# A change to a kernel

A Trainium2 kernel in raw Bass. Each change is traced through the code before it is run; then its result is given, and at the end why.

## The inputs

From the reference program:

~~~python
D_MODEL = 1024
BATCH = 1
SEQ = 512
DEPTH = 1
SB_HEADS = 8
SB_HEAD_DIM = 64
SB_WIDTH = SB_HEADS * SB_HEAD_DIM
SB_BLOCK = 128
GLA_HEADS = 4
GLA_DK = 64
GLA_DV = 128
GLA_KW = GLA_HEADS * GLA_DK
GLA_VW = GLA_HEADS * GLA_DV
GLA_RANK = 16
GLA_TAU = 16.0
GLA_CHUNK = 64
D_FF = 2816
CONV_WIDTH = 3
EPS = 1e-6
IN_SIZES = (SB_WIDTH, SB_WIDTH, SB_WIDTH,
            GLA_KW, GLA_KW, GLA_VW, GLA_VW,
            GLA_RANK,
            D_MODEL, D_MODEL)
IN_TOTAL = sum(IN_SIZES)
DEPTH_2 = 2
N_MIXERS = 2
N_A_LAYERS = (DEPTH_2 + 1) // 2
N_B_LAYERS = DEPTH_2 // 2
CHUNK = 128
GATE_WIDTH = D_MODEL
GATE_GROUPS = 8
GATE_GROUP_DIM = GATE_WIDTH // GATE_GROUPS
WINDOW_DILATIONS = ((128, 1), (512, 4), (2048, 16))
N_DIL_GROUPS = len(WINDOW_DILATIONS)
ATT_HEADS = 8
HEAD_DIM = 64
ATT_WIDTH = ATT_HEADS * HEAD_DIM
N_BUCKETS = 32
MAX_EXACT = N_BUCKETS // 2
REL_MAX_DISTANCE = max(w for w, _ in WINDOW_DILATIONS)
D_FF_2 = 4 * D_MODEL
NEG_INF = -1e30
def setup_inputs(seed=0):
    out = dict(first_inputs(seed))
    for name, value in second_inputs(seed + 1).items():
        if name != "x":
            out[name + "_2"] = value
    return out
def setup_inputs(seed=0):
    import zlib
    import numpy as np
    out = dict(_drawn_inputs(seed))
    spreads = {}
    factors = {'b_gate': 8.0,
     'b_alpha': 2.968,
     'gla_norm_g': 6.777,
     'norm_ffn_g': 3.176,
     'conv_b': 8.0,
     'a_ln_g_2': 2.889,
     'a_ln_b_2': 7.053}
    for name, (base, spread) in spreads.items():
        noise = np.random.default_rng([zlib.crc32(name.encode()), seed]).standard_normal(out[name].shape)
        drawn = base * np.exp(spread * noise) if base else spread * noise
        out[name] = __import__('jax').numpy.asarray(drawn.astype(out[name].dtype))
    for name, factor in factors.items():
        out[name] = (out[name] * factor).astype(out[name].dtype)
    return out
~~~

## The kernel

This version passes the check below. Parts that the changes do not touch are left out, as marked.

~~~python
import math
from contextlib import ExitStack
import numpy as np
import concourse.bass as bass
from concourse import mybir
F32 = mybir.dt.float32
F32R = mybir.dt.float32r
ALU = mybir.AluOpType
ACT = mybir.ActivationFunctionType
AX = mybir.AxisListType.X
P = 128
T = 512
D = 1024
KD = D // P
EPS = 1e-6
NT = T // P
FF = 2816
KF = FF // P
FF2 = 4096
SLOTS = 4
# ... lines 21 to 31 left out
GLA_PLAN = [("decay", 0), ("q", 0), ("cumulate", 0), ("k", 0), ("va", 0), ("scale", 0), ("vb", 0), ("gate", 0),
            ("turn", 0), ("gate", 1), ("states", 0), ("gate", 2), ("q", 1), ("outputs", 0), ("k", 1), ("norms", 0),
            ("decay", 1), ("va", 1), ("cumulate", 1), ("vb", 1), ("scale", 1), ("gate", 3), ("turn", 1),
# ... lines 35 to 38 left out
STREAM = [("ga", 1), ("gla", N_GLA), ("sb", N_SB), ("branch", 8), ("wout", 8), ("ffin", 2 * KF), ("ffout", 3 * KD),
          ("cgv", 8), ("cgu", 8), ("cgout", 8),
          ("up00", 16), ("down00", 16), ("up01", 16), ("down01", 16),
          ("dil", 36), ("dilout", 4),
          ("up10", 16), ("down10", 16), ("up11", 16), ("down11", 16)]
U0 = {}
NU = 0
for _name, _n in STREAM:
    U0[_name] = NU
    NU += _n
A0 = {}
NA = 0
for _name, _n in [("ga", 1), ("gla", N_GLA), ("sb", N_SB), ("branch", 16), ("wout", 8), ("ffin", 2 * KF), ("ffout", 8),
                  ("cgu", 8), ("cgout", 8), ("up00", 16), ("down00", 8), ("up01", 16), ("down01", 8),
                  ("dil", 36), ("dilout", 16), ("up10", 16), ("down10", 8), ("up11", 16), ("down11", 8)]:
    A0[_name] = NA
    NA += _n
X_SPLITS = ["wout", "final1", "cgout", "down01", "dilout"]
SQUARES = ["start", "wout", "ffout", "final1", "cgout", "down01", "dilout", "down11"]
X0 = {n: KD * (i + 1) for i, n in enumerate(X_SPLITS)}
S0 = {n: KD * i for i, n in enumerate(SQUARES)}
# ... lines 60 to 66 stand in the diff
G_MIX, G_FFN, G_FIN, G_MIX2, G_MLP2, G_FIN2, G_BG = 0, 1, 2, 3, 5, 7, 8
C_CONV = 80
# ... lines 69 to 74 stand in the diff
DEN, NMAX, ROW = 2 * DH, 2 * DH + 2, 2 * DH + 4
TICKS, LAG_T, LAG_V = 4, 2, 4
STEPS = 64
STEP_AT = {}
for _p in range(4):
    for _s in range(8):
# ... lines 81 to 90 left out
def at(base, i=None, step=0):
    return base if i is None else i * step + base
class Chain:
    def __init__(self, eng, sem):
        self.eng, self.sem, self.n, self.i, self.step = eng, sem, 0, None, 0
    def __call__(self, ins):
        self.n += 1
        ins.then_inc(self.sem, 1)
        self.eng.wait_ge(self.sem, at(self.n, self.i, self.step))
    def loop(self, i, step):
        self.i, self.step, self.first = i, step, self.n
# ... lines 102 to 105 left out
def build(nc, wst, xT, prm, cst, wup, wsT, bs, lngb, rb, onehot, fdram, out, upto=None):
    es = ExitStack()
    with es:
        def sb(name, shape, dt=F32, st=es):
            return st.enter_context(nc.sbuf_tensor(name, shape, dt))
# ... lines 111 to 116 left out
        xhi = sb("xhi", [P, KD, T], F32R)
        xlo = sb("xlo", [P, KD, T], F32R)
        par = sb("par", [P, NP])
        con = sb("con", [P, 4, P])
        ident, ones = con[:, 0, :], con[:, 3, :]
        trir = sb("trir", [P, 2, P], F32R)
        rbc = sb("rbc", [P, T])
# ... lines 124 to 127 left out
        rtok = sb("rtok", [P, NT])
        PS = es.enter_context(nc.psum_tensor("ps", [P, 8 * T], F32))
        def bank(b, n=1):
            return PS[:, b * T:(b + n) * T]
        with ExitStack() as m1:
# ... lines 133 to 148 left out
            with ExitStack() as m:
                sqk = sb("sqk", [P, 4, T], F32R, m)
                svf = sb("svf", [P, T], F32, m)
                svp = sb("svp", [P, 2, 2, NT, P], F32R, m)
# ... lines 153 to 156 left out
            with ExitStack() as m:
                yf = sb("yf", [P, 2, T], F32, m)
                yr = sb("yr", [P, 2, KD, T], F32R, m)
        with ExitStack() as m:
            hid = sb("hid", [P, 2, KF, T], F32R, m)
            apad = sb("apad", [P, T + 2], F32, m)
            cv = sb("cv", [P, 2, T], F32, m)
            gl = sb("gl", [P, 2, T], F32, m)
            gs = sb("gs", [P, T], F32, m)
        with ExitStack() as m:
            wsr = sb("wsr", [P, 2, KD, P], F32R, m)
            wsf = sb("wsf", [P, KD, P], F32, m)
            bsb = sb("bsb", [P, KD, P], F32, m)
# ... lines 170 to 180 stand in the diff
            ms = sb("ms", [P, 2, T], F32, m)
        with ExitStack() as m:
            oA = sb("oA", [P, NT, 4, ROW], F32, m)
            oB = sb("oB", [P, NT, 4, ROW], F32, m)
            oP = sb("oP", [P, NT, 4, ROW], F32, m)
# ... lines 186 to 190 left out
            cAB = sb("cAB", [P, 4, NT, 4, 2], F32, m)
            sb("behind_mlp", [P, 36 * T - 3 * NT * 4 * ROW - 23 * T - NT * 32], F32, m)
# ... lines 193 to 200 left out
        def out_pair(j):
            return (xhi[:, 0, :], xlo[:, 0, :]) if j == 2 else (orr[j][:, 0, :], orr[j][:, 1, :])
        def weigh(eng, p):
            return [eng.tensor_tensor(o, o, cAB[:, k, :, p, :].unsqueeze(3).to_broadcast([P, NT, 2, DH]), ALU.mult)
                    for k, o in ((k, tile[:, :, p, 0:DEN].rearrange("p t (x d) -> p t x d", d=DH)) for k, tile in ((1, oA), (2, oP)))]
        def hl(tile, k):
            return tile[:, 0, k, :], tile[:, 1, k, :]
# ... lines 208 to 210 left out
        s_unit = sem("unit_multiplied")
# ... lines 212 to 214 left out
        s_free = sem("acc_bank_free")
        s_xhi = sem("x_hi_done")
        s_x = sem("x_split_done")
# ... lines 218 to 221 left out
        s_rb = sem("inverse_rms_done")
        s_r = sem("operand_split_done")
# ... lines 224 to 239 left out
        s_cpe = sem("chunk_gating_multiplied")
        s_cdv = sem("chunk_gating_vector_done")
        s_cac = sem("chunk_gating_gelu_done")
# ... lines 243 to 279 left out
        def mm3(pe, o, w, x, first, done, **kw):
            pe.matmul(o, w[0], x[0], start=first, stop=False, **kw)
            pe.matmul(o, w[1], x[0], start=False, stop=False, **kw)
            return pe.matmul(o, w[0], x[1], start=False, stop=done, **kw)
        @block.sync
        def _(sp):
# ... lines 286 to 289 left out
            with sp.Fori(0, (LIM - 3) // 2, 1) as i:
                for j in range(2):
                    n = 3 + j
                    sp.wait_ge(s_split, at(n - 1, i, 2))
# ... lines 294 to 299 left out
        def _(pe):
            def unit_ready(u, i=None, s=0):
                pe.wait_ge(s_split, at(u + 1, i, s))
            def w_tile(slot, t, n=P):
                return whi[:, slot, t * P:t * P + n], wlo[:, slot, t * P:t * P + n]
            def acc_wait(a, i=None, s=0):
                if a >= 2:
                    pe.wait_ge(s_free, at(a - 1, i, s))
            def x_tile(k):
                return xhi[:, k, :], xlo[:, k, :]
            def dense(u, a, groups, xs, i=None, us=0, as_=0, tick=None):
                flat = [(g, t) for g, ts in enumerate(groups) for t in ts]
                for n, (g, (j, t, k)) in enumerate(flat):
                    if n == 0 or flat[n - 1][1][0] != j:
                        unit_ready(u + j, i, us)
                    first = n == 0 or flat[n - 1][0] != g
                    end = n + 1 == len(flat) or flat[n + 1][0] != g
                    if first:
                        acc_wait(a + g, i, as_)
                    ins = mm3(pe, bank((a + g) % 2), w_tile((u + j) % SLOTS, t), xs(k), first, end)
                    if n + 1 == len(flat) or flat[n + 1][1][0] != j:
                        ins.then_inc(s_unit, 1)
                    if tick and n % 2:
# ... lines 323 to 332 stand in the diff
                pe.matmul(bank(7), ones, ssum[:, :], start=True, stop=True).then_inc(s_nmm, 1)
            pe.wait_ge(s_con, 2)
            pe.wait_ge(s_par, 64)
            norm("start")
            pe.wait_ge(s_x, KD)
            dense(U0["ga"], A0["ga"], full(1), x_tile)
# ... lines 339 to 341 left out
            def turn(p):
                pe.wait_ge(s_free, A0["gla"] + GLA_UNITS.index(("vb", p)) + 1)
                pe.wait_ge(s_gdv, 1 + 13 * p + 3)
                for n, src in enumerate((gt[:, 7, :], gf[:, 2, :], gf[:, 3, :])):
                    for t in range(NT):
                        ins = pe.transpose(bank(2 + n)[:, t * P:(t + 1) * P], src[:, t * P:(t + 1) * P], ident)
                    ins.then_inc(s_gpe, 1)
                for x in range(2):
                    r = slice(64 * x, 64 * x + 64)
                    for t in range(NT):
                        c = slice(t * P, (t + 1) * P)
                        ins = mm3(pe, bank(5 + x)[:, c], (gqk[r, 2, c], gqk[r, 3, c]), (gqk[r, 0, c], gqk[r, 1, c]),
# ... lines 354 to 396 left out
            def branch(n, count):
                if n == 1:
                    pe.wait_ge(s_r, R0["osb"])
# ... lines 400 to 403 left out
            for p in range(4):
# ... lines 405 to 429 left out
                pe.wait_ge(s_free, a + 3)
# ... lines 431 to 451 left out
                for x in range(2):
                    for c in range(NT):
                        ins = mm3(pe, bank(2)[:, c * P:], (svp[:, 0, x, c, :], svp[:, 1, x, c, :]),
                                  (sspr[:, 0, x, CO[c]:CO[c] + T - P * c], sspr[:, 1, x, CO[c]:CO[c] + T - P * c]),
                                  x == 0 and c == 0, True, skip_group_check=True)
                ins.then_inc(s_spe, 1)
                if p < 3:
                    units(SB_V)
# ... lines 460 to 500 stand in the diff
                if g >= 4:
                    pe.wait_ge(s_cdv, g)
                for t in range(NT):
# ... lines 504 to 512 stand in the diff
                for g in range(4):
                    grp = max(0, g - 1)
                    ins = pe.matmul(bank(2 + g // 2)[0:8, (g % 2) * 256:(g % 2) * 256 + 256], ohs[:, 8 * grp:8 * grp + 8],
# ... lines 516 to 537 stand in the diff
                b = bank(2 + n % 2)
                if n % 8 == 0:
                    pe.wait_ge(s_dqk, 2 * (3 * p + (3 if part else 1)))
                if n >= 2:
                    pe.wait_ge(s_dlg, n - 1)
                if part == 0:
                    c = slice(T - (t + 1) * P, T - t * P)
                    k0 = (t - 1) * P if t else 0
                    ins = mm3(pe, b[:, 0:256] if t else b[:, 128:256], (dqk[r, 0, 0, c], dqk[r, 0, 1, c]),
                              (dqk[r, 0, 2, k0:(t + 1) * P], dqk[r, 0, 3, k0:(t + 1) * P]), True, True, skip_group_check=True)
                else:
                    for g in (1, 2):
                        ins = mm3(pe, b[:, 128 * (g - 1):128 * g], (dqk[r, g, 0, 3 - t::4], dqk[r, g, 1, 3 - t::4]),
                                  (dqk[r, g, 2, t::4], dqk[r, g, 3, t::4]), g == 1, True, skip_group_check=True)
                ins.then_inc(s_dlo, 1)
            def turned(n):
# ... lines 554 to 557 left out
                for j in range(0 if part or t else 1, 2):
                    ins = pe.transpose(bank(4 + n % 2)[:, j * P:(j + 1) * P], dp[:, n % 4, j * P:(j + 1) * P], ident)
# ... lines 560 to 581 left out
            def attend(k, q):
                if k and k % 3 == 0 and q == 1:
                    v = k // 3 - 1
                    pe.wait_ge(s_free, A0["dil"] + k)
                    if v:
                        pe.wait_ge(s_dvs, v)
                    for t in range(NT):
                        src = dvf[:, t * P:(t + 1) * P] if v % 3 == 0 else dvf[:, t::4]
                        ins = pe.transpose(bank(7)[:, t * P:(t + 1) * P], src, ident)
                    ins.then_inc(s_dtv, 1)
                n = STEP_AT.get(TICKS * k + q)
                if n is None:
                    return
                if LAG_T <= n < STEPS + LAG_T:
                    turned(n - LAG_T)
                if n >= LAG_V:
                    sums(n - LAG_V)
                if n < STEPS:
                    logits(n)
                if OUT_AT <= n < OUT_AT + KD:
                    m = n - OUT_AT
                    pe.wait_ge(s_r, R0["dilo"] + 3)
                    for k in range(3):
                        u, f = U0["dilout"] + (3 * m + k) // UT, (3 * m + k) % UT
                        if k == 0 or f == 0:
                            unit_ready(u)
                        if k == 0:
                            acc_wait(A0["dilout"] + m)
                        ins = mm3(pe, bank(m % 2), w_tile(u % SLOTS, f), out_pair(k), k == 0, k == 2)
                        if f == UT - 1:
                            ins.then_inc(s_unit, 1)
                    if m < KD - 1:
                        ins.then_inc(s_dop, 1)
                if n == TRANSPOSE_AT:
                    pe.wait_ge(s_pmr, 3)
                    pe.wait_ge(s_free, A0["dil"] + 36)
                    for j in range(2):
                        outputs_turned(j, j)
                if n == TRANSPOSE_AT + 1:
# ... lines 621 to 627 stand in the diff
            outputs_turned(3, 2)
            pe.wait_ge(s_r, R0["up10"])
            u = U0["dilout"] + 3
            unit_ready(u)
            for m in range(KD):
# ... lines 633 to 642 stand in the diff
            def hi(u, i=None, s=0):
                n = u + LOOK
                if n >= NU:
                    return
                act.wait_ge(s_raw[n % 2], at(16 * (n // 2 + 1), i, 8 * s))
                if n >= SLOTS:
                    act.wait_ge(s_unit, at(n - SLOTS + 1, i, s))
                act.activation(whi[:, n % SLOTS, :], raw[:, n % 2, :], ACT.Copy).then_inc(s_hi, 1)
            def x_hi(m, xn, g, sn, i=None, s=0, mi=None):
                hm = h[:, m, :]
                if sn >= 2:
                    act.wait_ge(s_ss, at(sn - 1, i, s))
                if g is not None:
                    act.activation(xhi[:, m, :], hm, ACT.Copy, scale=par[:, 8 * g + m:8 * g + m + 1] if mi is None else
# ... lines 657 to 660 left out
            def rms(name):
                act.wait_ge(s_nmm, N0[name] + 1)
                act.activation(rtmp[:, :], bank(7), ACT.Sqrt, bias=eps[:, 0:1], scale=1.0 / D).then_inc(s_nsq, 1)
            def residual(name, turns, nu, ng, g, first=0):
                u, a, sn = U0[name], A0[name], S0[first]
                step = nu // ng if nu >= ng else 1
                with act.Fori(0, turns, 1) as i:
                    for m in range(ng):
                        for j in range(m * step, (m + 1) * step):
                            hi(u + j, i, nu)
                        act.wait_ge(s_free, at(a + m + 1, i, ng))
# ... lines 672 to 688 left out
            for what, p in GLA_PLAN:
# ... lines 690 to 700 left out
                elif what == "cumulate":
# ... lines 702 to 704 left out
                    act.activation(gt[:, 6, :], gt[:, 3, :], ACT.Exp, scale=1 / TAU).then_inc(s_gac, 1)
                elif what == "norms":
                    for x in range(2):
                        act.wait_ge(s_gpe, E + 11 + x)
                        act.activation(gt[:, x, :], bank(2 + x), ACT.Sqrt, bias=eps[:, 0:1], scale=1.0 / VG).then_inc(s_gac, 1)
            for j in range(3):
                hi(U0["sb"] + j)
            for p in range(4):
# ... lines 713 to 729 left out
                act.wait_ge(s_free, A0["sb"] + SB_PAIR * p + SB_R + 1)
                act.activation(sgr[:, 1, :], sgr[:, 0, :], ACT.Exp, scale=-1.0).then_inc(s_sac, 1)
# ... lines 732 to 741 left out
            act.wait_ge(s_free, A0["branch"])
            for j in range(KD):
                if j:
                    hi(U0["branch"] + j)
# ... lines 746 to 750 left out
            residual("wout", 2, 4, 4, G_FFN, "wout")
            if not run["ffn1"]:
                return
            with act.Fori(0, KF // 2, 1) as i:
                for m in range(2):
                    hi(U0["ffin"] + 2 * m, i, 4)
                    hi(U0["ffin"] + 2 * m + 1, i, 4)
                    act.wait_ge(s_cv, at(m + 1, i, 2))
                    act.activation(gl[:, m, :], cv[:, m, :], ACT.Gelu_apprx_tanh).then_inc(s_ge, 1)
            residual("ffout", 2, 12, 4, None, "ffout")
            if run["cg"]:
                act.dma_start(wsf[:, :, :], wsT).then_inc(s_cld, 16)
                act.dma_start(bsb[:, :, :], bs.partition_broadcast(P)).then_inc(s_cld, 16)
                act.dma_start(lgb[:, :, :], lngb.partition_broadcast(P)).then_inc(s_cld, 16)
            for m in range(KD):
# ... lines 766 to 789 stand in the diff
                    up, dn = f"up{layer}{half}", f"down{layer}{half}"
                    k0 = 32 * layer + 16 * half
                    with act.Fori(0, 4, 1) as i:
                        for m in range(4):
                            hi(U0[up] + m, i, 4)
                            act.wait_ge(s_free, at(A0[up] + m + 1, i, 4))
                            act.activation(ms[:, m % 2, :], mr[:, m % 2, :], ACT.Square).then_inc(s_ms, 1)
                    if half == 0:
                        if layer == 0:
                            act.wait_ge(s_bdv, 2)
                            act.dma_start(fdram, fsb).then_inc(s_fst, 16)
                        with act.Fori(0, 2, 1) as i:
                            for m in range(8):
                                hi(U0[dn] + m, i, 8)
                        if layer == 0:
# ... lines 805 to 808 left out
                    elif layer == 0:
                        residual(dn, 2, 8, 4, g, "down01")
                    else:
                        for m in range(KD):
                            hi(U0[dn] + 2 * m)
                            hi(U0[dn] + 2 * m + 1)
                            act.wait_ge(s_free, A0[dn] + m + 1)
# ... lines 816 to 833 left out
            def attend(k, q):
                n = STEP_AT.get(TICKS * k + q)
                if n is None:
                    return
                if LAG_T <= n < STEPS + LAG_T:
                    m = n - LAG_T
                    c0 = 0 if m % 4 or m // 8 % 2 else 128
                    act.wait_ge(s_dtr, m + 1)
                    if m >= 4:
                        act.wait_ge(s_dpv, m - 3)
                    act.activation(dpt[:, m % 4, 0, c0:], bank(4 + m % 2)[:, c0:256], ACT.Copy).then_inc(s_dhi, 1)
                if n < STEPS:
                    p, part, x, t = step_of(n)
                    o, tt = (oB, 3 - t) if part else (oA, t)
                    c0 = 0 if t or part else 128
                    act.wait_ge(s_dlg, n + 1)
                    if n >= 4:
                        act.wait_ge(s_dtr, n - 3)
                    act.activation(dp[:, n % 4, c0:], dl[:, n % 4, c0:], ACT.Exp, bias=o[:, tt, p, NMAX + x:NMAX + x + 1],
                                   accum_out=o[:, tt, p, DEN + x:DEN + x + 1]).then_inc(s_dac, 1)
                if n == PERMUTE_AT:
                    permute(0, 3)
                if n in OUT_UNITS:
                    hi(U0["dilout"] + OUT_UNITS.index(n))
                if n == MERGE_AT:
                    factors(0, 0, 3)
# ... lines 860 to 867 left out
            for m in range(KD):
                if m == 1:
                    hi(U0["dilout"] + 3)
                act.wait_ge(s_free, A0["dilout"] + KD + m + 1)
# ... lines 872 to 877 left out
        def _(dve):
            chain = Chain(dve, s_dch)
            def lo(u, i=None, s=0):
                n = u + LOOK
                if n >= NU:
                    return
                dve.wait_ge(s_hi, at(n + 1, i, s))
                dve.tensor_tensor(wlo[:, n % SLOTS, :], raw[:, n % 2, :], whi[:, n % SLOTS, :].bitcast(F32),
                                  ALU.subtract).then_inc(s_split, 1)
            def x_lo(m, xn, g, i=None, s=0, mi=None):
                dve.wait_ge(s_xhi, at(xn + 1, i, s))
                gain = par[:, 8 * g + m:8 * g + m + 1] if mi is None else par[:, bass.ds(mi + 8 * g, 1)]
                dve.scalar_tensor_tensor(xlo[:, m, :], h[:, m, :], gain, xhi[:, m, :].bitcast(F32), ALU.mult,
                                         ALU.subtract).then_inc(s_x, 1)
            def inverse_rms(name):
                dve.wait_ge(s_nsq, N0[name] + 1)
                dve.reciprocal(rbc[:, :], rtmp[:, :]).then_inc(s_rb, 1)
                dve.wait_ge(s_rb, N0[name] + 1)
            def split(hi_, lo_, src, sem_=None):
                chain(dve.tensor_copy(hi_, src))
                ins = dve.tensor_tensor(lo_, src, hi_.bitcast(F32), ALU.subtract)
                if sem_ is None:
                    chain(ins)
                else:
                    ins.then_inc(sem_, 1)
            def residual(name, turns, nu, ng, g):
                u, a = U0[name], A0[name]
                step = nu // ng
                with dve.Fori(0, turns, 1) as i:
                    for m in range(ng):
                        for j in range(m * step, (m + 1) * step):
                            lo(u + j, i, nu)
                        dve.wait_ge(s_unit, at(u + (m + 1) * step, i, nu))
                        hm = h[:, i * ng + m, :]
                        dve.tensor_tensor(hm, hm, bank((a + m) % 2), ALU.add).then_inc(s_free, 1)
                        if g is not None:
                            x_lo(i * ng + m, X0[name] + m, g, i, ng, i * ng + m)
            def rows(u, a, dst, mul=rbc, op0=None, i=None, us=0):
                dve.wait_ge(s_unit, at(u + 1, i, us))
                dve.tensor_tensor(dst, bank(a % 2), mul[:, :], ALU.mult).then_inc(s_free, 1)
# ... lines 918 to 927 left out
            dve.wait_ge(s_free, 1)
            dve.tensor_copy(ga[:, :], gt[0:16, 0, :]).then_inc(s_gdv, 1)
            for what, p in GLA_PLAN:
# ... lines 931 to 935 left out
                elif what == "cumulate":
# ... lines 937 to 941 left out
                    dve.tensor_tensor_scan(cum, smask[:, :], gt[:, 0, :], 0.0, ALU.mult, ALU.add).then_inc(s_gdv, 1)
# ... lines 943 to 946 left out
                elif what == "scale":
                    dve.wait_ge(s_gac, 4 * p + 2)
                    dve.wait_ge(s_free, A0["gla"] + GLA_UNITS.index(("k", p)) + 1)
# ... lines 950 to 953 left out
                    dve.tensor_tensor(gt[:, 7, :], gf[:, 1, :], gt[:, 6, :], ALU.mult).then_inc(s_gdv, 1)
# ... lines 955 to 976 left out
                elif what == "outputs":
                    for x in range(2):
# ... lines 979 to 981 left out
                        dve.tensor_tensor(gatt[:, x, :], o, o, ALU.mult).then_inc(s_gdv, 1)
                elif what == "norms":
                    for x in range(2):
# ... lines 985 to 988 left out
                        dve.scalar_tensor_tensor(o, o, gg, gt[:, x, :], ALU.mult, ALU.mult).then_inc(s_gdv, 1)
            chain(dve.memset(svp[:, :, :, :, :].bitcast(F32), 0.0))
            def qk(u, a, p):
                for j in range(2):
# ... lines 993 to 997 left out
                    dve.scalar_tensor_tensor(dst, bank((a + j) % 2), DH ** -0.5 if j == 0 else 1.0, rbc[:, :], ALU.mult,
                                             ALU.mult).then_inc(s_free, 1)
                    dve.wait_ge(s_free, a + j + 1)
# ... lines 1001 to 1004 left out
            for p in range(4):
# ... lines 1006 to 1020 left out
                def softplus(x):
                    dve.wait_ge(s_sac, A + 1 + x)
                    dve.scalar_tensor_tensor(ssp[:, x, :], bank(2 + 3 * x, 3)[:, 0:CW], 0.0, sl[:, :], ALU.max,
                                             ALU.add).then_inc(s_sdv, 1)
# ... lines 1025 to 1057 left out
            for j in range(KD):
# ... lines 1059 to 1062 left out
                for m in range(2):
# ... lines 1064 to 1066 left out
                    dve.tensor_tensor(g, g, bank(a % 2), ALU.mult).then_inc(s_free, 1)
                    if j >= 4:
                        dve.wait_ge(s_free, a + 1)
# ... lines 1070 to 1083 left out
            with dve.Fori(0, KF // 2, 1) as i:
                chain.loop(i, 2 * 4)
                for m in range(2):
                    u, a = U0["ffin"] + 2 * m, A0["ffin"] + 2 * m
                    tap = lambda k: par[:, bass.ds(i * 8 + (C_CONV + 4 * m + k), 1)]
                    lo(u, i, 4)
                    rows(u, a, apad[:, 2:], i=i, us=4)
                    dve.wait_ge(s_free, at(a + 1, i, 4))
                    t = cv[:, m, :]
                    chain(dve.tensor_scalar(t, apad[:, 2:], tap(2), tap(3), ALU.mult, ALU.add))
                    chain(dve.scalar_tensor_tensor(t, apad[:, 1:T + 1], tap(1), t, ALU.mult, ALU.add))
                    dve.scalar_tensor_tensor(t, apad[:, 0:T], tap(0), t, ALU.mult, ALU.add).then_inc(s_cv, 1)
                    lo(u + 1, i, 4)
                    rows(u + 1, a + 1, gs[:, :], i=i, us=4)
                    dve.wait_ge(s_ge, at(m + 1, i, 2))
                    dve.wait_ge(s_free, at(a + 2, i, 4))
                    chain(dve.tensor_tensor(gl[:, m, :], gl[:, m, :], gs[:, :], ALU.mult))
                    k = i * 2 + m
                    split(hid[:, 0, k, :], hid[:, 1, k, :], gl[:, m, :], s_r)
                chain.end(KF // 2)
            residual("ffout", 2, 12, 4, None)
            inverse_rms("ffout")
            dve.wait_ge(s_sqd, S0["final1"])
            for m in range(KD):
                dve.scalar_tensor_tensor(h[:, m, :], h[:, m, :], par[:, 8 * G_FIN + m:8 * G_FIN + m + 1], rbc[:, :],
                                         ALU.mult, ALU.mult).then_inc(s_cv, 1)
                if m:
                    dve.wait_ge(s_cv, KF + m)
# ... lines 1112 to 1144 stand in the diff
                chain(dve.tensor_scalar(v, v, mv[:, t, 0:1], mv[:, t, 3:4], ALU.subtract, ALU.mult))
# ... lines 1146 to 1156 stand in the diff
                b4 = bank(2 + g % 4).rearrange("p (t c) -> p t c", c=P)
                m4 = rtm[:, g % 2, :].rearrange("p (t c) -> p t c", c=P)
# ... lines 1159 to 1166 stand in the diff
                for half in range(2):
                    up, dn = f"up{layer}{half}", f"down{layer}{half}"
                    k0 = 32 * layer + 16 * half
                    with dve.Fori(0, 4, 1) as i:
                        chain.loop(i, 4)
                        for m in range(4):
                            lo(U0[up] + m, i, 4)
                            dve.wait_ge(s_unit, at(U0[up] + m + 1, i, 4))
                            dve.scalar_tensor_tensor(mr[:, m % 2, :], bank((A0[up] + m) % 2), 0.0, rbc[:, :], ALU.max,
                                                     ALU.mult).then_inc(s_free, 1)
                            dve.wait_ge(s_ms, at(k0 + m + 1, i, 4))
                            k = i * 4 + m
                            split(mh[:, 0, k, :], mh[:, 1, k, :], ms[:, m % 2, :], s_r)
                        chain.end(4)
                    if half == 0:
                        if layer == 0:
# ... lines 1183 to 1185 left out
                    elif layer == 0:
                        residual_x(dn, g, "down01")
                    else:
                        for m in range(KD):
                            lo(U0[dn] + 2 * m)
                            lo(U0[dn] + 2 * m + 1)
                            dve.wait_ge(s_unit, U0[dn] + 2 * m + 2)
                            hm = h[:, m, :]
                            dve.tensor_tensor(hm, hm, bank((A0[dn] + m) % 2), ALU.add).then_inc(s_free, 1)
# ... lines 1195 to 1207 left out
            def out_of_bank(k):
# ... lines 1209 to 1216 left out
                dve.scalar_tensor_tensor(back, bank(a % 2), DH ** -0.5 if j == 0 else 1.0, rbc[:, :], ALU.mult,
                                         ALU.mult).then_inc(s_free, 1)
                dve.wait_ge(s_free, a + 1)
# ... lines 1220 to 1222 left out
            def merge(x, p0, p1):
# ... lines 1224 to 1233 left out
                chain(dve.tensor_tensor(dA, dA, c(1), ALU.mult))
                chain(dve.tensor_tensor(dB, dB, c(2), ALU.mult))
                chain(dve.tensor_tensor(dA, dA, dB, ALU.add))
                chain(dve.reciprocal(c(3), dA))
                chain(dve.tensor_tensor(c(1), c(1), c(3), ALU.mult))
                ins = dve.tensor_tensor(c(2), c(2), c(3), ALU.mult)
# ... lines 1240 to 1245 left out
                ins = dve.tensor_tensor(oA[:, :, p0, 0:DEN], oA[:, :, p0, 0:DEN], oP[:, :, p0, 0:DEN], ALU.add)
                ins.then_inc(s_mrg, 1)
            def add_part(m, part):
                if m < KD - 1:
                    dve.wait_ge(s_dop, (KD - 1) * part + m + 1)
                else:
                    dve.wait_ge(s_unit, U0["dilout"] + 3 + part)
                if part and m == 0:
                    dve.wait_ge(s_free, A0["dilout"] + KD)
                dve.tensor_tensor(h[:, m, :], h[:, m, :], bank(m % 2), ALU.add).then_inc(s_free, 1)
            def outputs_split(j, b):
                dve.wait_ge(s_otr, j + 1)
                b3 = bank(b).rearrange("p (t q) -> p t q", q=P)[:, :, ::-1]
                o_hi, o_lo = (o.rearrange("p (t q) -> p t q", q=P) for o in out_pair(j))
                split(o_hi, o_lo, b3, s_r)
            def attend(k, q):
                if k and k % 3 == 0 and q == 2:
                    v = k // 3 - 1
                    dve.wait_ge(s_dtv, v + 1)
                    if v >= 3:
                        dve.wait_ge(s_dpv, 16 * (v // 3) - (0 if v % 3 else 8))
                    split(dvt[:, v % 3, 0, :], dvt[:, v % 3, 1, :], bank(7), s_dvs)
                n = STEP_AT.get(TICKS * k + q)
                if n is None:
                    return
                if n < STEPS:
                    p, part, x, t = step_of(n)
                    o, tt = (oB, 3 - t) if part else (oA, t)
                    c0 = 0 if t or part else 128
                    b0 = 256 * part
                    dve.wait_ge(s_dlo, n + 1)
                    if n >= 4:
                        dve.wait_ge(s_dac, n - 3)
                    chain(dve.tensor_tensor(dl[:, n % 4, c0:], bank(2 + n % 2)[:, c0:256], bias[:, 2 * p + x, b0 + c0:b0 + 256], ALU.add))
                    dve.tensor_reduce(o[:, tt, p, NMAX + x:NMAX + x + 1], dl[:, n % 4, c0:], AX, ALU.max, negate=True).then_inc(s_dlg, 1)
                if LAG_T <= n < STEPS + LAG_T:
                    m = n - LAG_T
                    c0 = 0 if m % 4 or m // 8 % 2 else 128
                    dve.wait_ge(s_dhi, m + 1)
                    dve.tensor_tensor(dpt[:, m % 4, 1, c0:], bank(4 + m % 2)[:, c0:256], dpt[:, m % 4, 0, c0:].bitcast(F32),
                                      ALU.subtract).then_inc(s_dsp, 1)
                if n >= LAG_V and n % 4 == 3:
                    m = n - LAG_V
                    p, part, x, t = step_of(m)
                    dve.wait_ge(s_dpv, m + 1)
                    o3 = bank(6)[:, 0:256].rearrange("p (t d) -> p t d", d=DH)
                    o = oB[:, ::-1] if part else oA
                    dve.tensor_copy(o[:, :, p, x * DH:(x + 1) * DH], o3).then_inc(s_dof, 1)
                if n in OUT_UNITS:
                    lo(U0["dilout"] + OUT_UNITS.index(n))
                if OUT_AT < n <= OUT_AT + KD:
                    add_part(n - OUT_AT - 1, 0)
                if n == MERGE_AT:
                    merge(0, 0, 3)
                if n in SPLIT_AT:
                    j = SPLIT_AT.index(n)
                    outputs_split(j, (0, 1, 7)[j])
# ... lines 1303 to 1326 left out
            for m in range(KD):
                dve.scalar_tensor_tensor(h[:, m, :], h[:, m, :], par[:, 8 * G_FIN2 + m:8 * G_FIN2 + m + 1], rbc[:, :],
                                         ALU.mult, ALU.mult).then_inc(s_fin, 1)
        @block.gpsimd
        def _(pool):
# ... lines 1332 to 1381 left out
            for p in range(3):
# ... lines 1383 to 1385 left out
                pool.tensor_tensor(o, o, oP[:, :, p, 0:DEN], ALU.add).then_inc(s_pmr, 1)
# ... lines 1387 to 1420 left out
def stream(a):
# ... lines 1422 to 1436 left out
    def mlp(n):
        up, down = a["w_up_2"][n], a["w_down_2"][n]
# ... lines 1439 to 1452 left out
def params(a):
    g2 = a["mix_norm_g_2"], a["mlp_norm_g_2"]
    rows = [a["norm_mix_g"][0], a["norm_ffn_g"][0], a["norm_final_g"], g2[0][0], g2[0][1], g2[1][0], g2[1][1],
# ... lines 1456 to 1483 left out
~~~

## The check

Each version is built for the chip and then run in the instruction-level simulator with its race detector on. The run must end, and the outputs must be finite and agree with the reference within bounds. A version can fail by a data race, a semaphore race, a deadlock, NaN or inf, wrong values, a read of memory that it has not written, or a refusal by the build. The simulator fills memory that was never written with NaN and refuses most reads of bytes that still belong to an earlier tile.

## Change 1, to the kernel above

~~~diff
--- before.py
+++ after.py
@@ -60,7 +60,7 @@
 N0 = {n: i for i, n in enumerate(SQUARES)}
 R0 = {}
 _n = 0
-for _name, _c in [("ogla", 4), ("osb", 4), ("y", 8), ("ffin", KF), ("cgv", 4), ("ug", 8), ("up00", 16), ("up01", 16),
+for _name, _c in [("ogla", 4), ("osb", 4), ("y", 8), ("ffin", KF), ("v", 4), ("ug", 8), ("up00", 16), ("up01", 16),
                   ("dilo", 4), ("up10", 16), ("up11", 16)]:
     R0[_name] = _n
     _n += _c
@@ -69,6 +69,7 @@
 C_BA = C_CONV + 4 * KF
 C_GG = C_BA + 2
 NP = C_GG + 4
+CG_BANKS = (2, 3, 4, 5), (6, 7, 2, 3)
 CO = {0: 0, 1: 512, 3: 896, 2: 1024}
 CW = 1280
 LOGIT = 512
@@ -170,11 +171,13 @@
             lgb = sb("lgb", [P, 2, D], F32, m)
             vt = sb("vt", [P, NT, D], F32, m)
             vr = sb("vr", [P, 2, NT, D], F32R, m)
-            ugr = sb("ugr", [P, 2, KD, T], F32R, m)
+            ugh = sb("ugh", [P, KD, T], F32R, m)
+            with ExitStack() as m2:
+                uf = sb("uf", [P, KD, T], F32, m2)
+            ugl = sb("ugl", [P, KD, T], F32R, m)
             st6 = sb("st6", [P, NT, 2, 6], F32, m)
             mv = sb("mv", [P, NT, 4], F32, m)
             rtm = lgb[:, :, 0:T]
-            uf = vt[:, :, :].rearrange("p t (a b) -> p (t a) b", b=T)
         with ExitStack() as m:
             mh = sb("mh", [P, 2, 16, T], F32R, m)
             mr = sb("mr", [P, 2, T], F32, m)
@@ -323,10 +326,19 @@
                         tick(n // 2)
             def full(n_units):
                 return [[(j, k, k) for k in range(UT)] for j in range(n_units)]
-            def loop(name, turns, nu, groups, xs):
+            def fresh(xs, made, count):
+                def tile(k):
+                    pe.wait_ge(made, count + k + 1)
+                    return xs(k)
+                return tile
+            def loop(name, turns, nu, groups, xs, made, count, before=None):
                 u, a, g = U0[name], A0[name], len(groups)
                 assert nu % SLOTS == 0 and g % 2 == 0
-                with pe.Fori(0, turns, 1) as i:
+                dense(u, a, groups[:1], fresh(xs, made, count))
+                if before:
+                    norm(before)
+                dense(u, a + 1, groups[1:], xs)
+                with pe.Fori(1, turns, 1) as i:
                     dense(u, a, groups, xs, i, nu, g)
             def norm(name):
                 pe.wait_ge(s_ss, S0[name] + KD)
@@ -460,41 +472,41 @@
             branch(3, 2)
             pe.wait_ge(s_r, R0["y"])
             branch(5, 4)
-            pe.wait_ge(s_r, R0["ffin"])
-            loop("wout", 2, 4, full(4), lambda k: hl(yr, k))
-            norm("wout")
+            loop("wout", 2, 4, full(4), lambda k: hl(yr, k), s_r, R0["y"])
             if not run["ffn1"]:
                 return
-            pe.wait_ge(s_x, X0["wout"] + KD)
-            loop("ffin", KF // 2, 4, full(4), x_tile)
-            pe.wait_ge(s_r, R0["cgv"])
+            loop("ffin", KF // 2, 4, full(4), x_tile, s_x, X0["wout"], "wout")
             down = [[(3 * m + k // UT, k % UT, k) for k in range(KF)] for m in range(4)]
-            loop("ffout", 2, 12, down, lambda k: hl(hid, k))
+            loop("ffout", 2, 12, down, lambda k: hl(hid, k), s_r, R0["ffin"])
             norm("ffout")
-            norm("final1")
             if not run["cg"]:
                 return
-            pe.wait_ge(s_rb, N0["final1"] + 1)
-            for t in range(NT):
-                ins = pe.transpose(bank(2 + t)[:, 0:P], rbc[:, t * P:(t + 1) * P], ident)
-            ins.then_inc(s_cpe, 1)
-            pe.wait_ge(s_x, X0["final1"] + KD)
-            pe.wait_ge(s_cdv, 1)
             for f in range(2):
                 for j in range(4):
                     u = U0["cgv"] + 4 * f + j
                     unit_ready(u)
                     for kk in range(2):
                         k = 2 * j + kk
+                        if f == 0:
+                            pe.wait_ge(s_x, X0["final1"] + k + 1)
                         for t in range(NT):
-                            if f and k == 0:
-                                pe.wait_ge(s_cac, t + 1)
+                            if f and k == 0 and t == 1:
+                                pe.wait_ge(s_cdv, 1)
+                            if f and k == 0 and t >= 2:
+                                pe.wait_ge(s_cac, t - 1)
                             c = slice(t * P, (t + 1) * P)
-                            ins = mm3(pe, bank(2 + t), (xhi[:, k, c], xlo[:, k, c]),
+                            ins = mm3(pe, bank(CG_BANKS[f][t]), (xhi[:, k, c], xlo[:, k, c]),
                                       (whi[:, u % SLOTS, kk * T:(kk + 1) * T], wlo[:, u % SLOTS, kk * T:(kk + 1) * T]),
                                       k == 0, k == KD - 1)
                     ins.then_inc(s_unit, 1)
-            loop("cgu", 2, 4, full(4), x_tile)
+                    if f == 0 and j == 1:
+                        norm("final1")
+                    if f == 0 and j == 3:
+                        pe.wait_ge(s_rb, N0["final1"] + 1)
+                        for t in range(NT):
+                            ins = pe.transpose(bank(7)[:, t * P:(t + 1) * P], rbc[:, t * P:(t + 1) * P], ident)
+                        ins.then_inc(s_cpe, 1)
+            dense(U0["cgu"], A0["cgu"], full(8), x_tile)
             pe.wait_ge(s_r, R0["ug"])
             pe.wait_ge(s_cdv, 2)
             for g in range(KD):
@@ -504,9 +516,7 @@
                     ins = mm3(pe, bank(2 + g % 4)[:, t * P:(t + 1) * P], (vr[:, 0, t, g * P:(g + 1) * P], vr[:, 1, t, g * P:(g + 1) * P]),
                               (wsr[:, 0, g, :], wsr[:, 1, g, :]), t == 0, True, skip_group_check=True)
                 ins.then_inc(s_cpe, 1)
-            pe.wait_ge(s_r, R0["up00"])
-            loop("cgout", 2, 4, full(4), lambda k: hl(ugr, k))
-            norm("cgout")
+            loop("cgout", 2, 4, full(4), lambda k: (ugh[:, k, :], ugl[:, k, :]), s_r, R0["ug"])
             def bias_rows():
                 pe.wait_ge(s_dld, 32)
                 pe.wait_ge(s_bdv, 1)
@@ -516,22 +526,18 @@
                                     ohs[:, 24 + g * 256:24 + (g + 1) * 256], start=g % 2 == 0, stop=True, skip_group_check=True)
                 ins.then_inc(s_bmm, 1)
             def mlp(layer, before):
-                pe.wait_ge(s_x, X0[before] + KD)
                 m_t = lambda k: hl(mh, k)
                 for half in range(2):
-                    loop(f"up{layer}{half}", 4, 4, full(4), x_tile)
+                    loop(f"up{layer}{half}", 4, 4, full(4), x_tile, s_x, X0[before], None if half else before)
                     if layer == 0 and half == 0:
                         bias_rows()
-                    pe.wait_ge(s_r, R0[f"up{layer}{half}"] + 16)
                     groups = [[(2 * m + k // UT, k % UT, k) for k in range(16)] for m in range(4)]
-                    loop(f"down{layer}{half}", 2, 8, groups, m_t)
-                norm("down01" if layer == 0 else "down11")
+                    loop(f"down{layer}{half}", 2, 8, groups, m_t, s_r, R0[f"up{layer}{half}"])
             if not run["mlp0"]:
                 return
             mlp(0, "cgout")
             if not run["dil"]:
                 return
-            pe.wait_ge(s_x, X0["down01"] + KD)
             def logits(n):
                 p, part, x, t = step_of(n)
                 r = slice(64 * x, 64 * x + 64)
@@ -621,7 +627,10 @@
                     pe.wait_ge(s_dvs, 12)
                     outputs_turned(2, 7)
             for k in range(36):
-                dense(U0["dil"] + k, A0["dil"] + k, full(1), x_tile, tick=lambda q: attend(k, q))
+                xs = x_tile if k else fresh(x_tile, s_x, X0["down01"])
+                dense(U0["dil"] + k, A0["dil"] + k, full(1), xs, tick=lambda q: attend(k, q))
+                if k == 0:
+                    norm("down01")
             for tick in range(TICKS * 36, LAST_TICK):
                 attend(tick // TICKS, tick % TICKS)
             pe.wait_ge(s_mrg, 1)
@@ -633,10 +642,10 @@
                 acc_wait(A0["dilout"] + KD + m)
                 ins = mm3(pe, bank(m % 2), w_tile(u % SLOTS, m), out_pair(3), True, True)
                 ins.then_inc(s_dop if m < KD - 1 else s_unit, 1)
-            norm("dilout")
             if not run["mlp1"]:
                 return
             mlp(1, "dilout")
+            norm("down11")
         @block.scalar
         def _(act):
             chain = Chain(act, s_ach)
@@ -766,24 +775,26 @@
                 act.wait_ge(s_rb, N0["ffout"] + 1)
                 act.wait_ge(s_cv, KF + m + 1)
                 x_hi(m, None, G_MIX2, S0["final1"] + m)
+            hi(U0["cgv"])
             rms("final1")
             if not run["cg"]:
                 return
-            act.wait_ge(s_cdv, 1)
             for f in range(2):
                 for j in range(4):
-                    hi(U0["cgv"] + 4 * f + j)
+                    if f or j:
+                        hi(U0["cgv"] + 4 * f + j)
+                if f == 0:
+                    act.wait_ge(s_cdv, 1)
                 act.wait_ge(s_unit, U0["cgv"] + 4 * f + 4)
                 for t in range(NT):
-                    act.activation(vt[:, t, f * T:(f + 1) * T], bank(2 + t), ACT.Gelu, scale=rtok[:, t:t + 1]).then_inc(s_cac, 1)
+                    act.activation(vt[:, t, f * T:(f + 1) * T], bank(CG_BANKS[f][t]), ACT.Gelu, scale=rtok[:, t:t + 1]).then_inc(s_cac, 1)
             act.wait_ge(s_cdv, 3)
             for t in range(NT):
                 act.activation(mv[:, t, 2:3], mv[:, t, 1:2], ACT.Sqrt, bias=eps[:, 0:1]).then_inc(s_cac, 1)
-            with act.Fori(0, 2, 1) as i:
-                for m in range(4):
-                    hi(U0["cgu"] + m, i, 4)
-                    act.wait_ge(s_free, at(A0["cgu"] + m + 1, i, 4))
-                    act.activation(uf[:, i * 4 + m, :], uf[:, i * 4 + m, :], ACT.Gelu).then_inc(s_cac, 1)
+            for m in range(KD):
+                hi(U0["cgu"] + m)
+                act.wait_ge(s_free, A0["cgu"] + m + 1)
+                act.activation(uf[:, m, :], uf[:, m, :], ACT.Gelu).then_inc(s_cac, 1)
             residual("cgout", 2, 4, 4, G_MLP2, "cgout")
             def mlp(layer, g):
                 for half in range(2):
@@ -1112,33 +1123,35 @@
                     x_lo(m - 1, X0["final1"] + m - 1, G_MIX2)
             dve.wait_ge(s_cv, KF + KD)
             x_lo(KD - 1, X0["final1"] + KD - 1, G_MIX2)
+            lo(U0["cgv"])
             inverse_rms("final1")
             if not run["cg"]:
                 for m in range(KD):
                     dve.memset(rtmp[:, m:m + 1], 0.0).then_inc(s_fin, 1)
                 return
+            for j in range(1, 4):
+                lo(U0["cgv"] + j)
             dve.wait_ge(s_cpe, 1)
             for t in range(NT):
-                ins = dve.tensor_copy(rtok[:, t:t + 1], bank(2 + t)[:, 0:1])
+                ins = dve.tensor_copy(rtok[:, t:t + 1], bank(7)[:, t * P:t * P + 1])
             ins.then_inc(s_cdv, 1)
             dve.wait_ge(s_cpo, 1)
             split(wsr[:, 0, :, :], wsr[:, 1, :, :], wsf[:, :, :], s_cdv)
             dve.wait_ge(s_cld, 48)
-            for j in range(8):
-                lo(U0["cgv"] + j)
-                if j == 4 or j == 7:
-                    pass
+            for f in range(2):
+                if f:
+                    for j in range(4, 8):
+                        lo(U0["cgv"] + j)
+                for t in range(NT):
+                    dve.wait_ge(s_cac, NT * f + t + 1)
+                    chain(dve.bn_stats(st6[:, t, f, :], vt[:, t, f * T:(f + 1) * T]))
             for t in range(NT):
-                for f in range(2):
-                    dve.wait_ge(s_cac, NT * f + t + 1)
-                    ins = dve.bn_stats(st6[:, t, f, :], vt[:, t, f * T:(f + 1) * T])
-                    chain(ins)
                 ins = dve.bn_aggr(mv[:, t, 0:2], st6[:, t, :, :].rearrange("p a b -> p (a b)"))
                 if t < NT - 1:
                     chain(ins)
                 else:
                     ins.then_inc(s_cdv, 1)
-            for t in range(NT):
+            def layer_norm(t):
                 dve.wait_ge(s_cac, 8 + t + 1)
                 v = vt[:, t, :]
                 chain(dve.reciprocal(mv[:, t, 3:4], mv[:, t, 2:3]))
@@ -1146,11 +1159,11 @@
                 chain(dve.tensor_tensor(v, v, lgb[:, 0, :], ALU.mult))
                 chain(dve.tensor_tensor(v, v, lgb[:, 1, :], ALU.add))
                 split(vr[:, 0, t, :], vr[:, 1, t, :], v, s_r)
-            dve.wait_ge(s_r, R0["ug"])
-            with dve.Fori(0, 2, 1) as i:
-                for m in range(4):
-                    lo(U0["cgu"] + m, i, 4)
-                    rows(U0["cgu"] + m, A0["cgu"] + m, uf[:, i * 4 + m, :], i=i, us=4)
+            for m in range(KD):
+                lo(U0["cgu"] + m)
+                rows(U0["cgu"] + m, A0["cgu"] + m, uf[:, m, :])
+                if m % 2 == 0:
+                    layer_norm(m // 2)
             for g in range(KD):
                 dve.wait_ge(s_cpe, 2 + g)
                 dve.wait_ge(s_cac, 12 + g + 1)
@@ -1159,8 +1172,8 @@
                 row = bsb[:, g:g + 1, :].to_broadcast([P, NT, P])
                 dve.tensor_tensor(m4, b4, row, ALU.add).then_inc(s_cdv, 1)
                 dve.wait_ge(s_cdv, 4 + g)
-                chain(dve.tensor_tensor(uf[:, g, :], uf[:, g, :], rtm[:, g % 2, :], ALU.mult))
-                split(ugr[:, 0, g, :], ugr[:, 1, g, :], uf[:, g, :], s_r)
+                chain(dve.tensor_tensor(rtm[:, g % 2, :], uf[:, g, :], rtm[:, g % 2, :], ALU.mult))
+                split(ugh[:, g, :], ugl[:, g, :], rtm[:, g % 2, :], s_r)
             residual("cgout", 2, 4, 4, G_MLP2)
             inverse_rms("cgout")
             def mlp(layer, g):
~~~

### Trace

1. Hunks in order.
- R0 key "cgv" renamed "v"; counts unchanged.
- New `CG_BANKS = (2,3,4,5),(6,7,2,3)`.
- `ugr` becomes `ugh`, `ugl`; `uf` leaves `vt` and is allocated in the inner scope `m2`.
- PE: `fresh` waits per tile; `loop` peels trip 0 and runs `norm(before)` after its first group.
- PE: wout, ffin, ffout use the new `loop`; cgv waits on `s_x` per k and uses `CG_BANKS`; `norm("final1")` and the `rbc` transposes (now bank 7) move inside; cgu is unrolled.
- PE: cgout, mlp, dil use fresh waits; norms move.
- ACT: `hi(cgv)` before `rms("final1")`; the `s_cdv` wait moves; cgu unrolled.
- DVE: `lo` order, `rtok` from bank 7, `bn_stats` f-major, `layer_norm` interleaved with cgu, product into `rtm`.

2. Space and aliasing. `m2` closes before `ugl` is allocated, so `ugl` (16 KiB) takes the bytes of `uf`; the total is unchanged. DVE at g reads `uf[:, g]` after `dve.wait_ge(s_cac, 12 + g + 1)`, multiplies into `rtm` under `chain`, then writes `ugl[:, g]`, the same bytes. `uf[:, g]` is not read again. `ugl` is written under its own name before PE reads it. The chain orders the pair.

3. Fresh counts on `s_r`. R0: ogla 0, osb 4, y 8, ffin 16, v 38, ug 42, up00 50. wout waits 8+k+1, last 16, equal to the old `R0["ffin"]`. ffout: `down` group 0 has k up to 21, wait 16+22=38. cgout: 42+k+1, last 50. down: R0[up]+16 at k=15. The second dense `groups[1:]` at `a + 1` keeps j absolute; for ffout group 0 covers units 0..2, group 1 units 3..5, so each unit is incremented once. X0: wout 8, final1 16; ffin waits 8+k+1. In the second mlp half these waits are already met.

4. Does `norm(before)` after the first group deadlock? `norm("wout")` waits `s_ss` S0+8, driven by ACT's residual, which needs no ffin unit. Group 0 of ffin needs `s_split` u+1, produced LOOK units ahead; the value of LOOK is left out. `acc_wait(a)` needs a-1, freed by the wout residual. DVE's `rows` multiplies by `rbc` after `inverse_rms`; for wout those lines are left out; for cgout `inverse_rms("cgout")` stands before `mlp`. The norm order on `s_nmm` (down01 at dil k=0, dilout in up10, down11 last) still follows SQUARES.

5. Bank 7 at dil: `norm("down01")` follows dense k=0; the bank 7 transposes start at k=3, after `pe.wait_ge(s_free, A0["dil"] + k)`, whose increments come from DVE ops reading `rbc`, hence after ACT's read. `norm("dilout")` comes after group 0 of up10, which waits on `s_x`, later than `outputs_split` of bank 7 on DVE.

6. cgv supply, with u=U0["cgv"]. `hi(n)` for n=u'+LOOK waits `s_unit >= n-3`; `lo(u')` raises `s_split` to u'+LOOK+1. PE runs units u, u+1 before `norm("final1")`; they need `s_split >= u+2`. `lo(u)` is issued before `inverse_rms`, giving u+LOOK+1, enough for LOOK>=1. `hi(u)` needs `s_unit >= u+LOOK-3`, available for LOOK<=4. After the norm, ACT `rms`, DVE reciprocal, `lo(u+1..u+3)`; `hi(u+3)` needs `s_unit >= u+LOOK`. With LOOK=2, PE has done u+2; unit u+2 has split u+3. No cycle. PE then transposes after unit u+3, DVE copies `rtok`, `s_cdv`=1, ACT waits it after `hi(u+3)`.

7. Bank 7 in cgv. The transposes wait `s_rb` N0+1, after ACT's Sqrt read. f=1, t=1 writes bank 7 after `pe.wait_ge(s_cdv, 1)`, carried by the last of four DVE copies. f=1, t=0 writes bank 6, unused nearby. t=2,3 write banks 2,3 after `s_cac` 1,2, the Gelus of those banks. The transposes into column ranges of bank 7 overwrite and accumulate nothing. f=0 banks 2..5 had their last readers in the sb section, long ordered through `s_r`.

8. f=1 supply. Unit u+4 needs split u+5: `lo(u+2)` gives that for LOOK=2. With LOOK=2, units u+6, u+7 need `lo(u+4)`, `lo(u+5)`, issued after DVE's f=0 `bn_stats`, which wait `s_cac` 1..4. ACT issues the f=0 Gelus after `s_unit` u+4, then `hi(u+4..u+7)`; `hi(u+7)` needs `s_unit >= u+4+LOOK`, for LOOK=2 u+6, met by units with split up to u+6. `lo(u+7)` follows, all before the f=1 `bn_stats`. The chain completes.

9. `s_cac` counts: Gelus 1..8, Sqrt 9..12, `uf` Gelus 13..20, unchanged. `s_cdv`: rtok 1, wsr 2, aggr 3, g at 4+g. All increments come from one engine each, in the old order.

10. cgu interleave. PE `dense` cgu needs `s_split` U+1 (from `lo(u+7)` and earlier) and `acc_wait`. DVE m=0: `lo(U)` needs `hi(U)`, which ACT issues after the Sqrts, waiting `s_cdv` 3 from `bn_aggr`, issued earlier on DVE. `rows` writes `uf[:, 0]`, `s_free` A+1, ACT's Gelu waits that. `layer_norm(0)` waits `s_cac` 9. `layer_norm` at m=0,2,4,6 covers t=0..3, raising `s_r` to 42, which PE awaits. `uf` no longer aliases `vt`, so the dropped `dve.wait_ge(s_r, R0["ug"])` has a second possible job, taken next.

11. Did that wait also order `lgb` against `rtm`? `rtm = lgb[:, :, 0:T]`. `layer_norm(3)` reads `lgb` in two chained ops. The first `rtm` write follows `dve.wait_ge(s_cpe, 2 + g)`, and PE waits `s_r` 42 before that increment. Ordered. Most `uf` bytes earlier belonged to `hid`-scope tensors; PE finished ffout and ACT its `gl` writes before DVE's final1 work.

12. New `rtm` hazards. The product reads and writes `rtm[:, g % 2]` after `dve.wait_ge(s_cdv, 4 + g)`. `split` chains its copy; the subtract reads `rtm[:, g % 2]` and increments `s_r` only, with no DVE wait. At g+2 the add writes `m4`, the same slot. Is that write ordered after the subtract's read? In between, at g+1, DVE waits `s_cdv` 5+g and `chain` on its own later instructions. The Trainium skill, PSUM page, states the VectorE queue is strict FIFO; the hazard is a read followed, four instructions and three completed waits later, by a write on the same engine. Those waits on later instructions close it. The same form covers bank 7's four copies with one increment.

13. g-loop banks 2..5: bank 2,3 were last read by f=1 Gelus (`s_cac` 7,8), awaited by DVE's `bn_stats` before `s_r` 42. Banks 4,5 by `s_cac` 3,4. cgout group 0 may now start during the g loop, on banks 0/1, with `acc_wait` on A0["cgout"]-1 met by cgu `rows`. `xhi` is rewritten only after `s_free` from the cgout residual, when PE has ended cgu. For wout, the `xhi` writes follow group 0, which has awaited all `yr` tiles.

14. Weighing. No certain fault appears. Possible ones, by order met: a cycle in the cgv supply if LOOK differs from the assumed 2; a reported same-engine race on `rtm`; a refused access at the `uf`/`ugl` overlap. The riskiest new access is the `rtm` rewrite at g+2, closed by `dve.wait_ge(s_cdv, 4 + g)` and the chain at g+1. The version is expected to pass.

Verdict before the run: it passes the check (chance of passing: 66 in 100).

### Result

The version failed with a data race.

~~~text
PsumBankConflict: PSUM bank conflict (core 0): PE WRITE(ps) and the earlier DVE READ(ps) both use PSUM bank 1, partitions 0-31, and nothing orders them: the earlier instruction is DVE instruction #1359 and engine PE is only synchronized with DVE instructions through #1357.
Prior Instruction I-13650 : DVE TensorTensor wait:S[unit_multiplied]>=253 out=[dt.float32@h_set+3584:[[4096, 128], [1, 512]]] in=[dt.float32@h_set+3584:[[4096, 128], [1, 512]], dt.float32@ps_set+512:[[4096, 128], [1, 512]]] op=AluOpType.add  update:S[acc_bank_free]++1
Current Instruction I-7479 :  PE Matmult wait:S[x_split_done]>=41 out=[dt.float32@ps_set+512:[[4096, 128], [1, 512]]] in=[dt.float32r@xhi_set:[[4096, 128], [1, 512]], dt.float32r@whi_set+1024:[[4096, 128], [1, 128]]] start_tensor_calc=True stop_tensor_calc=False tile_size=(128, 128) tile_position=(0, 0) 
~~~

## Trying a fix

PE's write to bank 1 waits `s_x` 41, which is `X0["dilout"]` 40 plus 1: group 0 of `up10`. The earlier DVE read is `add_part(7, 1)`: `h[:, 7]`, bank `m % 2` = 1, waiting `s_unit` 253, or `U0["dilout"] + 4`. `dilout` picks banks by `m % 2`, but `up10` by `a % 2`, and `A0["up10"]` is odd. Two neighbouring accumulations thus share bank 1, while `acc_wait(a)` asks only `s_free >= a - 1`, which leaves the last add uncounted. The removed `X0[before] + KD` wait, 48, covered that add; `fresh(xs, made, count)` in `mlp` replaced it with 41. The repair can count the last add: `s_free >= A0["up10"]`. Renaming `dilout` banks would also disturb the output transposes in banks 0 and 1. The other printed peeled loops follow accumulators numbered by `a % 2`, or likely so for `branch`.

~~~diff
--- before.py
+++ after.py
@@ -645,4 +645,5 @@
             if not run["mlp1"]:
                 return
+            pe.wait_ge(s_free, A0["up10"])
             mlp(1, "dilout")
             norm("down11")
~~~

The 16 `add_part` calls of `dilout` bring `s_free` exactly to `A0["up10"]`, so PE now waits for the last read of bank 1. DVE needs only `s_unit` 253 for that add, which PE raises earlier, so no cycle arises, and no space or count changes. The per-tile `s_x` waits and the moved `norm("dilout")` stay. The remaining risk is a fault in the second MLP that this one hid, resting partly on left-out lines. Chance of passing: 86 in 100.

The patched version passed the check.

The run confirms that counting the last add closes the conflict, and the check found no second fault behind it; it was not run on a chip. The patch cures the fault, and gives up starting `up10` while that add is outstanding. The 16 `add_part` calls rest partly on left-out lines. Matching `dilout`'s banks to its accumulators would not disturb the transposes: `pe.wait_ge(s_r, R0["dilo"] + 3)` already orders their reads.

## Why change 1 failed

The rule comes from the code: `acc_wait(a)` waits until accumulator a-2 is freed, which suffices by itself only where accumulator a-1 lies in the other bank. Counting units back from `up10` gives `N_GLA + N_SB` = 40, so `A0["up10"]` = 233. Before the change, the wait for all eight tiles protected the bank.

A chip could meet this fault, if the two overlap in time: the Trainium skill, "PSUM — Partial Sum Buffer", states that a TensorE write overlapping a VectorE read of one bank and quadrant raises a collision error, and that the colliding read mostly gets wrong data (not run on a chip).

The trace in hindsight. No step checked banks 0 and 1 at the dilout-to-up10 boundary. Step 1 wrote "cgout, mlp, dil use fresh waits; norms move" and did not list the deleted `pe.wait_ge(s_x, X0[before] + KD)`. Step 5 reached the spot, "`norm("dilout")` comes after group 0 of up10, which waits on `s_x`", but tested bank 7 only. Steps 4 and 13 tested `acc_wait` for ffin and cgout; that every section follows `bank((a + g) % 2)` was assumed.

`N_GLA` and `N_SB` are left out, but every other printed count in `A0` before dilout is even except `("ga", 1)`, so the odd case had to be worked through.

Step 14's candidates (cgv supply, `rtm`, `uf`/`ugl`) stand unchanged in the patched version, which passed the simulator; its ranking missed the fault.

To carry over. When a wait for all tiles before a section is relaxed to per-tile waits, work out with real numbers which PSUM bank the first group writes and who last read it. A wait on count a-1 over two banks covers the bank by itself only if accumulation a-1 used the other bank; if it used the same one, its read must be ordered too, by a wait on count a or by another wait that follows that read.
